# A change to a kernel

A Trainium2 kernel in raw Bass. Each change is traced through the code before it is run; then its result is given, and at the end why.

## The inputs

From the reference program:

~~~python
D_MODEL = 1024
BATCH = 1
SEQ = 256
DEPTH = 1
DEC_BATCH = 8
DEC_SEQ = 1
PAST_LEN = 2048
PAGE_SIZE = 128
CONV_DIM = D_MODEL
CONV_W = 3
HEAD_DIM = 64
N_HEADS = D_MODEL // HEAD_DIM
N_KV = max(N_HEADS // 8, 1)
GROUP = N_HEADS // N_KV
WINDOW = 128
ATTN_BLOCK = 128
ATTN_SCALE = HEAD_DIM ** -0.5
N_BUCKETS = 32
MAX_DISTANCE = 128
NEG_INF = -1e30
N_EXPERTS = 32
TOP_K = 4
D_EXPERT = D_MODEL
SWIGLU_ALPHA = 1.702
SWIGLU_LIMIT = 7.0
MOE_BLOCK = 128
EPS = 1e-5
IN_SPLITS = (CONV_DIM, CONV_DIM, CONV_DIM, N_HEADS * HEAD_DIM, N_KV * HEAD_DIM, N_KV * HEAD_DIM, D_MODEL, D_MODEL)
IN_DIM = sum(IN_SPLITS)
kernel_name = 'hybrid_shortconv_swa_moe_step'
_drawn_inputs = setup_inputs
def setup_inputs(seed: int = 0) -> dict:
    key = jax.random.key(seed)
    ks = jax.random.split(key, 24)
    def nrm(k, shape, s):
        return jax.random.normal(k, shape, jnp.float32) * s
    win_buf = min(WINDOW, PAST_LEN)
    return {
        'x_prompt': nrm(ks[0], (BATCH, SEQ, D_MODEL), 1.0),
        'x_sample': nrm(ks[1], (DEC_BATCH, DEC_SEQ, D_MODEL), 1.0),
        'state_conv': nrm(ks[2], (DEPTH, DEC_BATCH, CONV_W - 1, CONV_DIM), 1.0),
        'cache_k_win': nrm(ks[3], (DEPTH, DEC_BATCH, win_buf, N_KV, HEAD_DIM), 1.0),
        'cache_v_win': nrm(ks[4], (DEPTH, DEC_BATCH, win_buf, N_KV, HEAD_DIM), 1.0),
        'rel_bias': nrm(ks[5], (N_BUCKETS, N_HEADS), 0.5),
        'attn_norm_w': 1.0 + nrm(ks[6], (DEPTH, D_MODEL), 0.01),
        'w_in': nrm(ks[7], (DEPTH, D_MODEL, IN_DIM), D_MODEL ** -0.5),
        'conv_w': nrm(ks[8], (DEPTH, CONV_W, CONV_DIM), CONV_W ** -0.5),
        'q_norm_w': 1.0 + nrm(ks[9], (DEPTH, HEAD_DIM), 0.01),
        'k_norm_w': 1.0 + nrm(ks[10], (DEPTH, HEAD_DIM), 0.01),
        'sinks': nrm(ks[11], (DEPTH, N_HEADS), 0.5),
        'w_out': nrm(ks[12], (DEPTH, D_MODEL, D_MODEL), D_MODEL ** -0.5),
        'ffn_norm_w': 1.0 + nrm(ks[13], (DEPTH, D_MODEL), 0.01),
        'w_router': nrm(ks[14], (DEPTH, D_MODEL, N_EXPERTS), D_MODEL ** -0.5),
        'b_router': nrm(ks[15], (DEPTH, N_EXPERTS), 0.01),
        'w_up': nrm(ks[16], (DEPTH, N_EXPERTS, D_MODEL, 2 * D_EXPERT), D_MODEL ** -0.5),
        'b_up': nrm(ks[17], (DEPTH, N_EXPERTS, 2 * D_EXPERT), 0.01),
        'w_down': nrm(ks[18], (DEPTH, N_EXPERTS, D_EXPERT, D_MODEL), D_EXPERT ** -0.5),
        'b_down': nrm(ks[19], (DEPTH, N_EXPERTS, D_MODEL), 0.01),
    }
def setup_inputs(seed=0):
    import zlib
    import numpy as np
    out = dict(_drawn_inputs(seed))
    spreads = {}
    factors = {'q_norm_w': 8.0,
     'k_norm_w': 4.485,
     'sinks': 41.36,
     'b_up': 8.0,
     'b_down': 8.0,
     'b_router': 2.928}
    for name, (base, spread) in spreads.items():
        noise = np.random.default_rng([zlib.crc32(name.encode()), seed]).standard_normal(out[name].shape)
        drawn = base * np.exp(spread * noise) if base else spread * noise
        out[name] = __import__('jax').numpy.asarray(drawn.astype(out[name].dtype))
    for name, factor in factors.items():
        out[name] = (out[name] * factor).astype(out[name].dtype)
    return out
~~~

## The kernel

This version passes the check below. Parts that the changes do not touch are left out, as marked.

~~~python
from contextlib import ExitStack
import numpy as np
import concourse.bass as bass
from concourse import mybir
from concourse.alu_op_type import AluOpType as ALU
F32 = mybir.dt.float32
BF16 = mybir.dt.bfloat16
I32 = mybir.dt.int32
ACT = mybir.ActivationFunctionType
AX = mybir.AxisListType
D = 1024
SEQ, DEC = 256, 8
NT = SEQ + DEC
KT = D // 128
HD, NKV, GROUP = 64, 2, 8
NH = NKV * GROUP
WIN = 128
NBUCKET, MAXDIST = 32, 128
NE, TOPK = 32, 4
FF = 1024
EPS = 1e-5
NEG = -1e30
ALPHA, LIMIT = 1.702, 7.0
TOK = [(0, 128), (128, 128), (256, DEC)]
CAP = 64
PASSES = -(-NT // CAP)
PAIRS = NE // 2
SLOTS = 6
SLOT = 4096
W_IN_CHUNKS, W_OUT_CHUNKS = 13, 2
FIRST_CHUNKS = W_IN_CHUNKS + W_OUT_CHUNKS
# ... lines 32 to 38 stand in the diff
        FIRST_PAIR[_j] = FIRST_CHUNKS + len(FIRST_PAIR)
LOOP_CHUNK = FIRST_CHUNKS - len(EXTRA)
def filled(c):
    proj = sum(n % SLOTS == c % SLOTS for n in range(min(c + 1, FIRST_CHUNKS)))
    experts = sum(n % SLOTS == c % SLOTS for n in range(FIRST_CHUNKS, c + 1))
    return 32 * proj + 16 * experts
def loop_filled(j):
    return filled(LOOP_CHUNK + PAIR_CHUNKS + j) - 16 * PAIR_CHUNKS // SLOTS
XIN, BG, CG, QC, KC_, VC_, GC, GA = 0, 1024, 2048, 3072, 4096, 4224, 4352, 5376
C_ID, C_BLK, C_TRI, C_ONE, C_IOTA, C_BUCKET, C_SEL, C_HEAD, C_N = 0, 128, 256, 384, 512, 577, 705, 737, 865
V_ANORM, V_FNORM, V_CONV, V_QN, V_KN, V_N = 0, 8, 16, 40, 41, 42
# ... lines 50 to 71 left out
    for c, (kind, half) in enumerate(groups):
# ... lines 73 to 79 left out
    after = {n: [] for n in range(len(TILES))}
# ... lines 81 to 95 left out
    for n, what, part in ((14, "s_scores", 0), (15, "s_scores", 1), (16, "s_bias", 0), (18, "s_norm", 0),
                          (21, "s_turn", 0), (24, "s_values", 0), (31, "s_values", 1)):
# ... lines 98 to 110 left out
BRANCH = [("out", (2, 0)), ("out", (0, 0)), ("x_cols", 0), ("rms", 2), ("out", (0, 1)), ("x_cols", 1), ("logits", 2),
          ("s_split", 0), ("out", (1, 0)), ("x_cols", 2), ("rms", 0), ("part", (0, 3)), ("x_cols", 3), ("logits", 0),
          ("part", (3, 6)), ("count", 0), ("part", (6, KT)), ("out", (1, 1)), ("x_cols", 4), ("rms", 1),
          ("logits", 1), ("gather", 1), ("count", 1)]
FILLS_OF = {"tile": 0, "square_in": 0, "split": 0, "qknorm": 0, "scores": 0, "bias": 0, "exp": 0, "norm": 0, "turn": 0, "s_norm": 0, "out": 0, "rms": 0,
            "s_split": 0, "part": 0, "gather": 0}
FILL, _n = {}, 0
for _s in STEPS + BRANCH + [("x_turn", 0), ("x_turn", 1)]:
    _n += FILLS_OF.get(_s[0], 1)
# ... lines 120 to 125 stand in the diff
DVE_TILES = [sum(t[0] not in BY_ACT for t in TILES[:n]) for n in range(len(TILES) + 1)]
XIN_END = [18, 34]
VECS = 6
class Count:
    def __init__(self, sem, base=0):
        self.sem, self.n = sem, base
# ... lines 132 to 134 left out
def build(nc, x_prompt, x_sample, state_conv, cache_k, cache_v, rel_bias, attn_norm_w, w_in, conv_w, q_norm_w,
          k_norm_w, sinks, w_out, ffn_norm_w, w_router, b_router, w_up, b_up, w_down, b_down, consts,
          y_prompt, y_sample, conv_prompt, k_prompt, v_prompt, conv_sample, k_sample, v_sample):
    with ExitStack() as ctx:
        def sb(name, shape, dt=F32):
            return ctx.enter_context(nc.sbuf_tensor(name, shape, dt))
        def sem(name):
            return ctx.enter_context(nc.semaphore(name))
        ring = sb("ring", [128, SLOTS, SLOT])
# ... lines 144 to 164 left out
        area = sb("area", [128, AREA])
        class Area:
            def __init__(self, at):
                self.at = at
            def take(self, n):
                self.at += n
                assert self.at <= AREA
                return area[:, self.at - n:self.at]
# ... lines 173 to 182 left out
        probT = one.take(2048).rearrange("p (b h q) -> p b h q", b=2, h=8)
# ... lines 184 to 190 left out
        vR = yc[:, 0, 0:SEQ]
        sprobT = sb("sprobT", [128, 128])
        two = Area(2 * KT * NT)
# ... lines 194 to 203 stand in the diff
        gpick = two.take(3 * 128).rearrange("p (m e s) -> p m e s", m=3, e=2)
        bias_down = two.take(D // 2).bitcast(BF16)
        assert two.at <= 3 * KT * NT + KT * (NT + 2) + 2 * NT + KT * NT
# ... lines 207 to 215 stand in the diff
        bias_up = two.take(FF).bitcast(BF16)
        extra = [extra0, extra1, area[:, 0:SLOT]]
        s_parts = tmp[:].rearrange("p a n -> p (a n)")[:, 0:D // 2].bitcast(BF16)
# ... lines 219 to 221 left out
        s_pick = stab[:, 0:CAP].bitcast(BF16).rearrange("p (e s) -> p e s", e=2)
# ... lines 223 to 234 left out
        pA = ctx.enter_context(nc.psum_tensor("pA", [128, 2048], F32))
        pB = ctx.enter_context(nc.psum_tensor("pB", [128, 2, 512], F32))
        pM = ctx.enter_context(nc.psum_tensor("pM", [128, 2, 512], F32))
        rev_dram = nc.dram_tensor("rev_scratch", (NH, 3 * WIN), F32, kind="Internal")
        x_loaded = [sem(f"x_loaded{m}") for m in range(3)]
        consts_loaded = sem("consts_loaded")
        vecs_loaded = sem("vecs_loaded")
        fnorm_loaded = sem("fnorm_loaded")
# ... lines 243 to 248 stand in the diff
        bias_left = sem("bias_left")
        misc_full = sem("misc_full")
        misc_free = sem("misc_free")
# ... lines 252 to 297 left out
        pick_ready = sem("pick_ready")
        s_pick_ready = sem("s_pick_ready")
# ... lines 300 to 306 left out
        sel_ready = sem("sel_ready")
        up_done = sem("up_done")
        glu_ready = sem("glu_ready")
        sig_ready = sem("sig_ready")
        a_ready = sem("a_ready")
        aT_full = sem("aT_full")
        aT_ready = sem("aT_ready")
        down_done = sem("down_done")
        y_ready = sem("y_ready")
        y_ready_dve = sem("y_ready_dve")
        stored = sem("stored")
        final_stored = sem("final_stored")
        w_router_sb = sb("w_router_sb", [128, KT, NE])
        block = ctx.enter_context(nc.Block())
        def w_in_chunk(c):
# ... lines 322 to 326 left out
            if kind == "q":
                col = QC + t * HD
                dst = ring[:, c % SLOTS, :].rearrange("p (k h n) -> p k h n", k=KT, h=2)
                return [(dst[:, :, h], w[:, :, col + 512 * h:col + 512 * h + 256]) for h in range(2)]
            col = CHUNK_COL[kind] + t * 128
            dst = ring[:, c % SLOTS, :].rearrange("p (k n) -> p k n", k=KT)
            return [(dst[:, k:k + 4], w[:, k:k + 4, col:col + 512]) for k in (0, 4)]
        @block.sync
        def _(sp):
            sp.dma_start(x[:, 0, :], x_prompt[0, 0:128, :]).then_inc(x_loaded[0], 16)
            sp.dma_start(x[0:DEC, 2, :], x_sample.rearrange("b t d -> (b t) d")).then_inc(x_loaded[2], 16)
            for row, src in ((V_QN, q_norm_w), (V_KN, k_norm_w)):
                sp.dma_start(rows[row:row + 1, :].rearrange("a (h d) -> a h d", h=2),
                             bass.AP(src.tensor, src.offset, [[0, 1], [0, 2], [1, HD]])).then_inc(vecs_loaded, 16)
            sp.dma_start(rb[:], rel_bias).then_inc(vecs_loaded, 16)
            for c in range(FIRST_CHUNKS):
                if c >= SLOTS:
                    sp.wait_ge(ring_free, c - SLOTS + 1)
                if c < W_IN_CHUNKS:
                    parts = w_in_chunk(c)
                else:
                    n = c - W_IN_CHUNKS
                    wo = w_out[:, 512 * n:512 * n + 512].rearrange("(t p) n -> p t n", p=128)
                    dst = ring[:, c % SLOTS, :].rearrange("p (t n) -> p t n", t=KT)
                    parts = [(dst[:, t:t + 4], wo[:, t:t + 4]) for t in (0, 4)]
                for dst, src in parts:
# ... lines 353 to 368 stand in the diff
                        sp.wait_ge(misc_free, FILL["values", 3])
                    elif EXTRA[j] == 1:
# ... lines 371 to 399 stand in the diff
                           state_conv.rearrange("b j d -> (b j) d")).then_inc(state_loaded, 16)
            pool.dma_start(k_cache, cache_k.rearrange("b s h d -> s b (h d)")).then_inc(k_cache_loaded, 16)
            pool.wait_ge(misc_free, FILL["bias_table", 0])
            pool.dma_start(rev_dram[:, :], rev_sb).then_inc(rev_stored, 16)
            pool.dma_start(w_router_sb[:], w_router.rearrange("(k p) e -> p k e", p=128)).then_inc(wr_loaded, 16)
            pool.dma_start(brouter[:], bass.AP(b_router.tensor, b_router.offset, [[0, 128], [1, NE]])).then_inc(wr_loaded, 16)
            pool.dma_start(fnorm[:].rearrange("p (j r) -> p j r", r=UP_ROWS),
                           ffn_norm_w.rearrange("(j p r) -> p j r", p=128, r=UP_ROWS)).then_inc(fnorm_loaded, 16)
            pool.wait_ge(rev_stored, 16)
            def load_table(t0):
                for kv in range(NKV):
                    h0 = kv * GROUP + t0
                    src = bass.AP(rev_dram, h0 * 3 * WIN, [[1, 128], [3 * WIN, 4], [1, 2 * WIN]])
                    pool.dma_start(table[:, 4 * kv:4 * kv + 4, :], src).then_inc(table_loaded, 16)
            load_table(0)
            pool.wait_ge(misc_free, FILL["h_cols", 0])
# ... lines 416 to 421 left out
            pool.wait_ge(misc_free, FILL["v_rows", 0])
# ... lines 423 to 426 left out
            pool.wait_ge(misc_free, FILL["k_rows", 0])
# ... lines 428 to 431 left out
            pool.wait_ge(misc_free, FILL["conv_rows", 1])
            pool.dma_start(conv_prompt[0, 0], conv_row[0:2, :]).then_inc(stored, 16)
            pool.dma_start(conv_sample[0, :, 1, :], conv_row[2:2 + DEC, :]).then_inc(stored, 16)
            pool.wait_ge(misc_free, FILL["values", 3])
            for src, raw, loaded in ((b_up, raw_up, bias_loaded[0]), (b_down, raw_down, bias_loaded[1])):
                for j in range(3):
                    pool.dma_start(raw[32 * j:32 * j + 32], src).then_inc(loaded, 16)
            pool.wait_ge(stored, 16 * 8)
        @block.scalar
        def _(act):
# ... lines 442 to 464 left out
            for what, a in STEPS:
                if what == "square_in":
# ... lines 467 to 469 left out
                    src = kT if a == 0 else qT[:, a - 1, :]
# ... lines 471 to 495 left out
                elif what == "turn":
                    blocks = UNITS[a][0] + 1
                    act.wait_ge(turned, a + 1)
                    if a:
                        act.wait_ge(misc_free, FILL["values", a - 1])
# ... lines 501 to 504 left out
                elif what == "split":
                    raw, parts = ((raw_up, bias_up), (raw_down, bias_down))[a % 2]
                    if a < 2:
                        act.wait_ge(bias_loaded[a], 48)
                        nc.scalar.activation(parts[0:96, :], raw[0:96], ACT.Copy).then_inc(bias_cast, 1)
# ... lines 510 to 520 left out
            for what, a in BRANCH:
                if what == "out":
                    a, half = a
# ... lines 524 to 532 left out
                elif what == "rms":
# ... lines 534 to 538 left out
                    nc.scalar.activation(hn[0:r, a, :], x[0:r, a, :], ACT.Copy,
                                         scale=stat[0:r, 12 + a:13 + a]).then_inc(hn_ready, 1)
            for n, a in enumerate((2, 0, 1)):
                r = TOK[a][1]
                act.wait_ge(ex_in, n + 1)
# ... lines 544 to 559 stand in the diff
            over = act.value_load(flag[0:1, 0:1], min_val=0, max_val=1)
            with act.If(over > 0):
                with act.Fori(1, PASSES) as q:
                    with act.Fori(0, PAIRS) as i:
                        pair(q * PAIRS + i, i)
        @block.vector
        def _(dve):
            V = nc.vector
            step = Count(dve_step)
            def link(ins):
                ins.then_inc(dve_step, 1)
                dve.wait_ge(dve_step, step.next())
            misc = Count(misc_full)
            def misc_bank():
                n = misc.next()
                dve.wait_ge(misc_full, n)
# ... lines 576 to 587 left out
            V.tensor_scalar(stat[:, 4:6], stat[:, 0:2], 1.0 / D, EPS, ALU.mult, ALU.add).then_inc(norm_in, 1)
# ... lines 589 to 591 left out
            V.tensor_scalar(hn[:, 0, :], x[:, 0, :], stat[:, 8:9], None, ALU.mult).then_inc(h_ready, 1)
            dve.wait_ge(norm_sq, 2)
            V.tensor_scalar(stat[0:DEC, 6:7], stat[0:DEC, 2:3], 1.0 / D, EPS, ALU.mult, ALU.add).then_inc(norm_in, 1)
            dve.wait_ge(norm_rt, 2)
            link(V.reciprocal(stat[0:DEC, 10:11], stat[0:DEC, 6:7]))
            V.tensor_scalar(hn[0:DEC, 2, :], x[0:DEC, 2, :], stat[0:DEC, 10:11], None, ALU.mult).then_inc(h_ready, 1)
            def columns(n, scale):
                m, k0, nk = COLS[n]
                t0, r = TOK[m]
                src = misc_bank()[:, 0:nk * r].rearrange("p (k n) -> p k n", k=nk)
                dst = hT[:, k0:k0 + nk, t0:t0 + r]
# ... lines 603 to 607 left out
            for what, a in STEPS:
# ... lines 609 to 618 left out
                elif what == "tile":
                    kind, _, _, t = TILES[a]
                    src = pB[:, a % 2, 0:NT]
                    if kind in ("k", "q", "v"):
                        dve.wait_ge(tile_full, a + 1)
                        dst = {"k": kT, "v": vT, "q": qT[:, t, :]}[kind]
# ... lines 625 to 664 left out
                elif what == "qknorm":
                    dve.wait_ge(rt_out, a + 1)
                    link(V.reciprocal(rt[:], rt[:]))
                    dst, w = (kT, V_KN) if a == 0 else (qT[:, a - 1, :], V_QN)
# ... lines 669 to 730 left out
                elif what == "values":
                    q, t0 = UNITS[a]
                    b = misc_bank()
                    dst = ya[:].rearrange("p (kv j) n -> p kv j n", kv=NKV)
# ... lines 735 to 781 left out
            for what, a in BRANCH:
                if what == "out":
                    a, half = a
# ... lines 785 to 840 left out
                elif what == "logits":
# ... lines 842 to 859 left out
                    V.tensor_tensor(c, c, e, ALU.add).then_inc(mask_ready, 1)
                    V.tensor_scalar(stat[rows_, 52 + a:53 + a], top8[rows_, a, 0:1], -1.0, None,
                                    ALU.mult).then_inc(ex_in, 1)
# ... lines 863 to 867 left out
            def gathered(half, b):
                return V.tensor_copy(xrow[:, 512 * half:512 * half + 512], b)
            def x_turned(half, b):
                return V.tensor_tensor(xsT[:, 4 * half:4 * half + 4, :], b.rearrange("p (k s) -> p k s", k=4),
                                       fw[:, 4 * half:4 * half + 4, :], ALU.mult)
            for half in range(2):
                dve.wait_ge(first_full, half + 1)
                gathered(half, pA[:, 512 * half:512 * half + 512]).then_inc(first_rows, 1)
            dve.wait_ge(fnorm_loaded, 16)
            for half in range(2):
                x_turned(half, misc_bank()).then_inc(misc_free, 1)
# ... lines 879 to 882 left out
            V.tensor_tensor(pick[:, 2], iota.to_broadcast([128, 2, CAP]),
                            t32[:, 2, 0:2].unsqueeze(2).to_broadcast([128, 2, CAP]), ALU.is_equal).then_inc(pick_ready, 1)
            V.memset(pos[:, :, PASSES * NE:], -1.0)
            V.tensor_scalar(pos[:, :, 0:NE], t32[:], -1.0, None, ALU.add)
            for n, a in enumerate((2, 0, 1)):
# ... lines 888 to 894 left out
                link(V.tensor_scalar(g, g, stat[rows_, 61:62], None, ALU.mult))
            for q in range(1, PASSES):
                V.tensor_scalar(pos[:, :, q * NE:(q + 1) * NE], t32[:], -1.0 - CAP * q, None, ALU.add)
                for j in range(3):
                    V.tensor_scalar(s_pos[32 * j:32 * j + DEC, q * NE:(q + 1) * NE], t32[0:DEC, 2, :], -1.0 - CAP * q, None,
                                    ALU.add)
            dve.wait_ge(total_full, 1)
            link(V.tensor_reduce(stat[:, 60:61], pB[:, 1, 0:NE], AX.X, ALU.max))
            link(V.tensor_scalar(flag_f32[:], stat[0:1, 60:61], float(CAP), None, ALU.is_gt))
            V.tensor_copy(flag[0:1, 0:1], flag_f32[:]).then_inc(flag_ready, 1)
            misc0 = misc.n
# ... lines 906 to 912 stand in the diff
                    nonlocal n
                    n += 1
                    ins.then_inc(dve_step, 1)
                    dve.wait_ge(dve_step, base + n)
                def bank(k):
                    dve.wait_ge(misc_full, PAIR_FILLS * g + (misc0 + k + 1))
                    return pM[:, (misc0 + k) % 2, :]
                V.tensor_copy(sel[0:96], cst[0:96, C_SEL:C_SEL + NE][:, bass.ds(i * 2, 2)].unsqueeze(2)
                              .to_broadcast([96, 2, CAP])).then_inc(sel_ready, 1)
                dve.wait_ge(pick_ready, g + 1)
                V.tensor_tensor(gpick, pick, gate[:, :, bass.ds(i * 2, 2)].unsqueeze(3)
                                .to_broadcast([128, 3, 2, CAP]), ALU.mult).then_inc(gpick_ready, 1)
# ... lines 925 to 964 stand in the diff
        @block.tensor
        def _(pe):
            fills = Count(misc_full)
            def misc_bank():
                if fills.n >= 2:
                    pe.wait_ge(misc_free, fills.n - 1)
                return pM[:, (fills.next() - 1) % 2, :]
            def matmul(out, w, m, start=True, stop=True):
                return pe.matmul(out, w, m, start=start, stop=stop, skip_group_check=True)
            def tr(out, src):
                return pe.transpose(out, src, ident[0:src.shape[0], 0:src.shape[0]])
            def columns(n, src, b):
# ... lines 977 to 979 left out
                mms[-1].then_inc(misc_full, 1)
# ... lines 981 to 988 left out
            for what, a in STEPS:
                if what == "vectors":
                    tr(misc_bank()[:, 0:V_N], rows[0:V_N, :]).then_inc(misc_full, 1)
                elif what == "bias_table":
                    matmul(misc_bank()[0:NH, 0:128], rb[:], cst[0:NBUCKET, C_BUCKET:C_BUCKET + 128]).then_inc(misc_full, 1)
# ... lines 994 to 1000 left out
                elif what == "tile":
                    kind, c, j, t = TILES[a]
                    if j == 0:
                        pe.wait_ge(ring_full[c % SLOTS], filled(c))
                    if a == 0:
                        pe.wait_ge(misc_free, FILL["h_cols", 0])
# ... lines 1007 to 1142 left out
            for what, a in BRANCH:
                if what == "out":
# ... lines 1145 to 1147 left out
                    if a == 2:
                        for ch in (W_IN_CHUNKS, W_IN_CHUNKS + 1):
                            pe.wait_ge(ring_full[ch % SLOTS], filled(ch))
                        for k0 in (0, 4):
                            pe.wait_ge(sig_used, KT + k0 + 4)
                            for n in range(2):
                                for j in range(4):
                                    mm = matmul(pB[32 * j:32 * j + r, n, :], yc[:, k0 + j, t0:t0 + r],
                                                w[n][:, k0 + j], start=(k0 == 0), stop=(k0 == 4))
                                    if k0 == 0 and n == 0 and j == 0:
                                        mm.then_inc(ring_free, 1)
# ... lines 1159 to 1166 left out
                elif what == "x_cols":
# ... lines 1168 to 1170 left out
                    if a in (2, 4):
                        mm.then_inc(ring_free, 1)
# ... lines 1173 to 1176 left out
                elif what == "logits":
                    b = misc_bank()
                    t0, r = TOK[a]
                    pe.wait_ge(misc_free, FILL["x_cols", {2: 0, 0: 2, 1: 3}[a]])
                    pe.wait_ge(wr_ready, 1)
                    for k in range(KT):
                        if a == 1 and k == 4:
                            pe.wait_ge(misc_free, FILL["x_cols", 4])
                        mm = matmul(b[0:r, 0:NE], hT[:, k, t0:t0 + r], w_router_sb[:, k, :],
                                    start=(k == 0), stop=(k == KT - 1))
                    mm.then_inc(misc_full, 1)
                elif what == "gather":
                    first_gather(0, 1)
                    pe.wait_ge(s_parts_ready, 1)
                    pe.wait_ge(s_pick_ready, 1)
# ... lines 1192 to 1194 left out
                elif what == "count":
# ... lines 1196 to 1204 left out
                    matmul(b[:, 0:NE], count_w[:, 0, :], mask[:, a, :], start=False).then_inc(misc_full, 1)
            for m in (2, 0, 1):
                rs = TOK[m][1]
                mm = matmul(pB[:, 1, 0:NE], count_w[0:rs, 1, :], mask[0:rs, m, :], start=(m == 2), stop=(m == 1))
            mm.then_inc(total_full, 1)
            pe.wait_ge(first_pick, 2)
# ... lines 1211 to 1225 stand in the diff
                    o = 128 * (k % 4)
                    mm = tr(b[:, o:o + 128], xrow[:, f + k % 2:f + 256:2])
                mm.then_inc(misc_full, 1)
            for half in range(2):
                b = misc_bank()
                pe.wait_ge(first_rows, half + 1)
                x_turn(b, half)
# ... lines 1233 to 1239 stand in the diff
                def chunk(j):
                    if first and j in EXTRA:
                        pe.wait_ge(extra_full[EXTRA[j]], 16)
                        return extra[EXTRA[j]], False
                    if first:
                        c = FIRST_PAIR[j]
                        pe.wait_ge(ring_full[c % SLOTS], filled(c))
                    else:
# ... lines 1248 to 1327 stand in the diff
_INS = ["x_prompt", "x_sample", "state_conv", "cache_k_win", "cache_v_win", "rel_bias", "attn_norm_w", "w_in",
        "conv_w", "q_norm_w", "k_norm_w", "sinks", "w_out", "ffn_norm_w", "w_router", "b_router", "w_up", "b_up",
        "w_down", "b_down"]
# ... lines 1331 to 1350 left out
~~~

## The check

Each version is built for the chip and then run in the instruction-level simulator with its race detector on. The run must end, and the outputs must be finite and agree with the reference within bounds. A version can fail by a data race, a semaphore race, a deadlock, NaN or inf, wrong values, a read of memory that it has not written, or a refusal by the build. The simulator fills memory that was never written with NaN and refuses most reads of bytes that still belong to an earlier tile.

## Change 1, to the kernel above

~~~diff
--- before.py
+++ after.py
@@ -32,7 +32,8 @@
 UP_CHUNKS, DOWN_CHUNKS = KT, KT // 2
 UP_ROWS, DOWN_ROWS = 2, 4
 PAIR_CHUNKS = UP_CHUNKS + DOWN_CHUNKS
-EXTRA = {4: 0, 5: 1, 8: 2}
+EXTRA = {2: 0, 3: 1, 8: 2}
+FIRST_ORDER = [0, 1, 4, 5, 2, 3, 6, 7, 8, 9, 10, 11]
 FIRST_PAIR = {}
 for _j in range(PAIR_CHUNKS):
     if _j not in EXTRA:
@@ -120,6 +121,7 @@
     FILL[_s] = _n
 PRE_FILLS = _n
 PAIR_FILLS = 10
+REGATHER = 4
 OUTPUTS = [(0, 0), (1, 0), (0, 1), (1, 1)]
 BY_ACT = ("cg", "gc", "ga")
 ACT_TILES = [sum(t[0] in BY_ACT for t in TILES[:n]) for n in range(len(TILES) + 1)]
@@ -194,10 +196,10 @@
         xrow = conv_row
         xsT = two.take(1024).rearrange("p (k s) -> p k s", k=KT)
         extra0 = area[:, two.at:two.at + SLOT]
-        act_out = two.take(FF)
-        aT = two.take(1024).rearrange("p (k s) -> p k s", k=KT)
+        act_out = two.take(FF).rearrange("p (e f) -> p e f", e=2)
+        aT = two.take(1024).rearrange("p (e r s) -> p e r s", e=2, r=DOWN_ROWS)
         y_pair = two.take(D)
-        glu = two.take(FF)
+        glu = two.take(FF).rearrange("p (e f) -> p e f", e=2)
         pick = two.take(3 * 128).rearrange("p (m e s) -> p m e s", m=3, e=2)
         spare = area[:, two.at:two.at + D // 2]
         gateT = two.take(NT)
@@ -207,9 +209,9 @@
         two.at = 3 * KT * NT + KT * (NT + 2) + 2 * NT + KT * NT
         extra1 = area[:, two.at:two.at + SLOT]
         raw_up = two.take(2 * FF)
-        lin = two.take(FF)
-        raw_down = lin
-        sig = two.take(FF)
+        raw_down = two.take(FF)
+        lin = raw_down.rearrange("p (e f) -> p e f", e=2)
+        sig = two.take(FF).rearrange("p (e f) -> p e f", e=2)
         NPOS = PASSES * NE + 2
         pos = two.take(3 * NPOS).rearrange("p (m e) -> p m e", m=3)
         sel = two.take(64).bitcast(BF16).rearrange("p (e s) -> p e s", e=2)
@@ -243,6 +245,7 @@
         sink_loaded = sem("sink_loaded")
         ring_full = [sem(f"ring_full{s}") for s in range(SLOTS)]
         ring_free = sem("ring_free")
+        last_full = sem("last_full")
         extra_full = [sem(f"extra_full{n}") for n in range(len(EXTRA))]
         dve_step = sem("dve_step")
         bias_cast = sem("bias_cast")
@@ -353,16 +356,24 @@
                     sp.dma_start(dst, src).then_inc(ring_full[c % SLOTS], 16)
             up = w_up.rearrange("(i e) (j p r) n -> e j i p (r n)", e=2, p=128, r=UP_ROWS)
             down = w_down.rearrange("(i e) (j p r) n -> e j i p (r n)", e=2, p=128, r=DOWN_ROWS)
-            def load(dst, full, j, i):
-                rows_of, n = (up, j) if j < UP_CHUNKS else (down, j - UP_CHUNKS)
-                src = rows_of[n % 2, n // 2, bass.ds(i, 1)].rearrange("a p n -> (a p) n")
-                sp.dma_start(dst, src).then_inc(full, 16)
-            def pair(g, i):
+            def rows_of(j, i):
+                if j < UP_CHUNKS:
+                    src = up[j // 4, j % 4, bass.ds(i, 1)]
+                else:
+                    src = down[(j - UP_CHUNKS) // 2, j % 2, bass.ds(i, 1)]
+                return src.rearrange("a p n -> (a p) n")
+            def pair(g, i, last=False):
                 for j in range(PAIR_CHUNKS):
                     c = LOOP_CHUNK + j
+                    dst, full = ring[:, c % SLOTS, :], ring_full[c % SLOTS]
                     sp.wait_ge(ring_free, PAIR_CHUNKS * g + (c - SLOTS + 1))
-                    load(ring[:, c % SLOTS, :], ring_full[c % SLOTS], j, i)
-            for j in range(PAIR_CHUNKS):
+                    if last and j == PAIR_CHUNKS - 1:
+                        half = SLOT // 2
+                        sp.dma_start(dst[:, 0:half], rows_of(j, i)[:, 0:half]).then_inc(full, 16)
+                        sp.dma_start(dst[:, half:], rows_of(j, i)[:, half:]).then_inc(last_full, 16)
+                    else:
+                        sp.dma_start(dst, rows_of(j, i)).then_inc(full, 16)
+            for j in FIRST_ORDER:
                 if j in EXTRA:
                     if EXTRA[j] == 0:
                         sp.wait_ge(sig_used, 2 * KT)
@@ -371,29 +382,31 @@
                         sp.wait_ge(bias_cast, SPLITS)
                     else:
                         sp.wait_ge(misc_free, FILL["logits", 1])
-                    load(extra[EXTRA[j]], extra_full[EXTRA[j]], j, 0)
+                    sp.dma_start(extra[EXTRA[j]], rows_of(j, 0)).then_inc(extra_full[EXTRA[j]], 16)
                 else:
                     c = FIRST_PAIR[j]
                     sp.wait_ge(ring_free, c - SLOTS + 1)
-                    load(ring[:, c % SLOTS, :], ring_full[c % SLOTS], j, 0)
-            with sp.Fori(1, PAIRS) as i:
+                    sp.dma_start(ring[:, c % SLOTS, :], rows_of(j, 0)).then_inc(ring_full[c % SLOTS], 16)
+            with sp.Fori(1, PAIRS - 1) as i:
                 pair(i, i)
+            pair(PAIRS - 1, PAIRS - 1, last=True)
             def store(fills):
-                for m in range(2):
-                    sp.wait_ge(misc_free, fills - len(OUTPUTS) + OUTPUTS.index((m, 1)))
-                    sp.dma_start(y_prompt[0, 128 * m:128 * m + 128, :], x[:, m, :]).then_inc(final_stored, 16)
-                sp.wait_ge(misc_free, fills)
+                for k, (m, h) in enumerate(OUTPUTS):
+                    f = slice(512 * h, 512 * h + 512)
+                    sp.wait_ge(misc_free, fills + k + 1)
+                    sp.dma_start(y_prompt[0, 128 * m:128 * m + 128, f], x[:, m, f]).then_inc(final_stored, 16)
+                sp.wait_ge(misc_free, fills + len(OUTPUTS) + 1)
                 sp.dma_start(y_sample.rearrange("b t d -> (b t) d"), x[0:DEC, 2, :]).then_inc(final_stored, 16)
-            store(PRE_FILLS + PAIR_FILLS * PAIRS)
+            store(PRE_FILLS + PAIR_FILLS * (PAIRS - 1) + 1)
             sp.wait_ge(flag_ready, 1)
             over = sp.value_load(flag[0:1, 0:1], min_val=0, max_val=1)
-            sp.wait_ge(final_stored, 48)
+            sp.wait_ge(final_stored, 80)
             with sp.If(over > 0):
                 with sp.Fori(1, PASSES) as q:
                     with sp.Fori(0, PAIRS) as i:
                         pair(q * PAIRS + i, i)
-                store(PRE_FILLS + PAIR_FILLS * PAIRS * PASSES)
-                sp.wait_ge(final_stored, 96)
+                store(PRE_FILLS + PAIR_FILLS * PAIRS * PASSES - 5)
+                sp.wait_ge(final_stored, 160)
         @block.gpsimd
         def _(pool):
             pool.dma_start(conv_row[0:2 * DEC, :],
@@ -544,16 +557,19 @@
                 nc.scalar.activation(gate[0:r, a, :], lg[0:r, a, :], ACT.Exp,
                                      bias=stat[0:r, 52 + a:53 + a]).then_inc(ex_out, 1)
             def pair(g, i):
-                for h in range(2):
-                    f = slice(512 * h, 512 * h + 512)
-                    act.wait_ge(glu_ready, 2 * g + (h + 1))
-                    nc.scalar.activation(sig[:, f], glu[:, f], ACT.Sigmoid, scale=ALPHA).then_inc(sig_ready, 1)
-                for h in range(2):
-                    act.wait_ge(aT_full, 2 * g + (h + 1))
-                    nc.scalar.activation(aT[:, 4 * h:4 * h + 4, :].rearrange("p k s -> p (k s)"),
-                                         pA[:, 1024 * h:1024 * h + 512], ACT.Copy).then_inc(aT_ready, 1)
+                for e in range(2):
+                    act.wait_ge(glu_ready, 2 * g + (e + 1))
+                    nc.scalar.activation(sig[:, e, :], glu[:, e, :], ACT.Sigmoid, scale=ALPHA).then_inc(sig_ready, 1)
+                    if e == 0:
+                        act.wait_ge(aT_full, 2 * g + 1)
+                        nc.scalar.activation(aT[:, 0].rearrange("p r s -> p (r s)"), pA[:, 0:512], ACT.Copy).then_inc(aT_ready, 1)
+                act.wait_ge(aT_full, 2 * g + 2)
+                nc.scalar.activation(aT[:, 1].rearrange("p r s -> p (r s)"), pA[:, 1024:1536], ACT.Copy).then_inc(aT_ready, 1)
                 act.wait_ge(down_done, 2 * g + 1)
-                nc.scalar.activation(y_pair[:, 0:512], pB[:, 0, :], ACT.Copy).then_inc(y_ready, 1)
+                nc.scalar.activation(y_pair[0:64, 0:512], pB[0:64, 0, :], ACT.Copy)
+                nc.scalar.activation(y_pair[0:64, 512:1024], pB[64:128, 0, :], ACT.Copy)
+                act.wait_ge(down_done, 2 * g + 2)
+                nc.scalar.activation(y_pair[64:128, 0:512], pB[0:64, 1, :], ACT.Copy).then_inc(y_ready, 1)
             with act.Fori(0, PAIRS) as i:
                 pair(i, i)
             act.wait_ge(flag_ready, 1)
@@ -906,7 +922,7 @@
             assert misc0 == PRE_FILLS, misc0
             step0 = step.n
             LINKS = 4
-            def pair(g, i):
+            def pair(g, i, last=False):
                 n = 0
                 base = step0 + LINKS * g
                 def link(ins):
@@ -925,40 +941,51 @@
                 dve.wait_ge(gpick_ready, g + 1)
                 picks(pos[:, :, bass.ds((g + 1) * 2, 2)], 0).then_inc(pick_ready, 1)
                 s_picks(s_pos[0:96, bass.ds((g + 1) * 2, 2)]).then_inc(s_pick_ready, 1)
-                u = pA[:].rearrange("p (f two) -> p two f", two=2)
-                for h in range(2):
-                    f = slice(512 * h, 512 * h + 512)
-                    dve.wait_ge(up_done, 2 * g + (h + 1))
-                    V.tensor_scalar(glu[:, f], u[:, 0, f], LIMIT, None, ALU.min).then_inc(glu_ready, 1)
-                    link(V.tensor_scalar(lin[:, f], u[:, 1, f], -LIMIT, LIMIT, ALU.max, ALU.min))
-                    dve.wait_ge(glu_ready, 2 * g + (h + 1))
-                    link(V.scalar_tensor_tensor(out=lin[:, f], in0=lin[:, f], scalar=1.0, in1=glu[:, f],
+                u = pA[:].rearrange("p (e f two) -> p two e f", e=2, two=2)
+                for e in range(2):
+                    dve.wait_ge(up_done, 2 * g + (e + 1))
+                    V.tensor_scalar(glu[:, e, :], u[:, 0, e], LIMIT, None, ALU.min).then_inc(glu_ready, 1)
+                    link(V.tensor_scalar(lin[:, e, :], u[:, 1, e], -LIMIT, LIMIT, ALU.max, ALU.min))
+                    dve.wait_ge(glu_ready, 2 * g + (e + 1))
+                    link(V.scalar_tensor_tensor(out=lin[:, e, :], in0=lin[:, e, :], scalar=1.0, in1=glu[:, e, :],
                                                 op0=ALU.add, op1=ALU.mult))
-                    dve.wait_ge(sig_ready, 2 * g + (h + 1))
-                    V.tensor_tensor(act_out[:, f], lin[:, f], sig[:, f], ALU.mult).then_inc(a_ready, 1)
-                for half in range(2):
-                    gathered(half, bank(half)).then_inc(misc_free, 1)
-                V.tensor_copy(gateT, bank(2)[:, 0:NT]).then_inc(misc_free, 1)
+                    dve.wait_ge(sig_ready, 2 * g + (e + 1))
+                    V.tensor_tensor(act_out[:, e, :], lin[:, e, :], sig[:, e, :], ALU.mult).then_inc(a_ready, 1)
+                k = 0
+                if not last:
+                    for half in range(2):
+                        gathered(half, bank(half)).then_inc(misc_free, 1)
+                    k = 2
+                V.tensor_copy(gateT, bank(k)[:, 0:NT]).then_inc(misc_free, 1)
+                k += 1
+                if not last:
+                    for half in range(2):
+                        x_turned(half, bank(3 + half)).then_inc(misc_free, 1)
+                    k = 5
                 dve.wait_ge(down_done, 2 * g + 2)
-                V.tensor_copy(y_pair[:, 512:1024], pB[:, 1, :]).then_inc(y_ready_dve, 1)
-                for half in range(2):
-                    x_turned(half, bank(3 + half)).then_inc(misc_free, 1)
-                for k, (m, h) in enumerate(OUTPUTS):
+                V.tensor_copy(y_pair[64:128, 512:1024], pB[64:128, 1, :]).then_inc(y_ready_dve, 1)
+                for m, h in OUTPUTS:
                     xo = x[:, m, 512 * h:512 * h + 512]
-                    V.tensor_tensor(xo, bank(5 + k), xo, ALU.add).then_inc(misc_free, 1)
-                b = bank(9)
+                    V.tensor_tensor(xo, bank(k), xo, ALU.add).then_inc(misc_free, 1)
+                    k += 1
+                b = bank(k)
                 for h in range(2):
                     xo = x[0:DEC, 2, 512 * h:512 * h + 512]
                     ins = V.tensor_tensor(xo, b[32 * h:32 * h + DEC], xo, ALU.add)
                 ins.then_inc(misc_free, 1)
-                dve.wait_ge(misc_free, PAIR_FILLS * g + (misc0 + PAIR_FILLS))
+                dve.wait_ge(misc_free, PAIR_FILLS * g + (misc0 + k + 1))
                 assert n == LINKS
-            with dve.Fori(0, PAIRS) as i:
+            with dve.Fori(0, PAIRS - 1) as i:
                 pair(i, i)
+            pair(PAIRS - 1, PAIRS - 1, last=True)
             dve.wait_ge(flag_ready, 1)
             over = dve.value_load(flag[0:1, 0:1], min_val=0, max_val=1)
             with dve.If(over > 0):
-                dve.wait_ge(final_stored, 48)
+                dve.wait_ge(final_stored, 80)
+                n = PRE_FILLS + PAIR_FILLS * PAIRS - REGATHER
+                for k in range(REGATHER):
+                    dve.wait_ge(misc_full, n + k + 1)
+                    (gathered, x_turned)[k // 2](k % 2, pM[:, (n + k) % 2, :]).then_inc(misc_free, 1)
                 with dve.Fori(1, PASSES) as q:
                     with dve.Fori(0, PAIRS) as i:
                         pair(q * PAIRS + i, i)
@@ -1211,15 +1238,12 @@
             pe.wait_ge(hn_ready, 3)
             for h in range(2):
                 first_gather(1, h).then_inc(first_full, 1)
-            def gather(bank, half):
-                b = bank(half)
+            def gather(b, half):
                 f = slice(512 * half, 512 * half + 512)
                 for m in range(2):
                     matmul(b[:], pick[:, m].rearrange("p e s -> p (e s)"), hn[:, m, f], start=(m == 0), stop=False)
-                return b, f
-            def gather_sample(b, f):
-                matmul(b[:], s_pick[0:96].rearrange("p e s -> p (e s)"), s_parts[0:96, f],
-                       start=False).then_inc(misc_full, 1)
+                matmul(b[:], s_pick[0:96].rearrange("p e s -> p (e s)"),
+                       s_parts[0:96, f], start=False).then_inc(misc_full, 1)
             def x_turn(b, half):
                 for k in range(4 * half, 4 * half + 4):
                     f = 256 * (k // 2)
@@ -1233,7 +1257,7 @@
             misc0 = fills.n
             assert misc0 == PRE_FILLS, misc0
             pe.wait_ge(bias_cast, SPLITS)
-            def pair(g, i, first=False):
+            def pair(g, i, first=False, last=False):
                 def bank(k):
                     pe.wait_ge(misc_free, PAIR_FILLS * g + (misc0 + k - 1))
                     return pM[:, (misc0 + k) % 2, :]
@@ -1248,80 +1272,104 @@
                         c = LOOP_CHUNK + j
                         pe.wait_ge(ring_full[c % SLOTS], 16 * PAIR_CHUNKS // SLOTS * g + loop_filled(j))
                     return ring[:, c % SLOTS, :], True
-                for k in range(KT):
-                    if k % 4 == 0:
-                        if first:
-                            pe.wait_ge(misc_free, FILL["x_turn", k // 4])
-                        else:
-                            pe.wait_ge(misc_free, PAIR_FILLS * g + (misc0 - PAIR_FILLS + 4 + k // 4))
-                    if k % UP_ROWS == 0:
-                        w = [chunk(k + e) for e in range(2)]
-                    if k == KT - 1:
-                        pe.wait_ge(sel_ready, g + 1)
-                    for n in range(4):
-                        o = 2048 * (k % UP_ROWS) + 512 * n
-                        for e in range(2):
-                            mm = matmul(pA[64 * e:64 * e + 64, 512 * n:512 * n + 512], xsT[:, k, 64 * e:64 * e + 64],
-                                        w[e][0][:, o:o + 512], start=(k == 0), stop=False)
-                            if k % UP_ROWS == UP_ROWS - 1 and n == 3 and w[e][1]:
-                                mm.then_inc(ring_free, 1)
-                        if k == KT - 1:
-                            for e in range(2):
-                                mm = matmul(pA[64 * e:64 * e + 64, 512 * n:512 * n + 512], sel[0:96, e, :],
-                                            bias_up[0:96, 512 * n:512 * n + 512], start=False)
-                            if n % 2:
-                                mm.then_inc(up_done, 1)
-                pe.wait_ge(pick_ready, g + 2)
-                for half in range(2):
-                    part = gather(bank, half)
-                    if half == 0:
-                        pe.wait_ge(s_pick_ready, g + 2)
-                    gather_sample(*part)
-                for half in range(2):
-                    pe.wait_ge(a_ready, 2 * g + (half + 1))
-                    for k in range(4):
-                        o = 1024 * half + 128 * k
-                        mm = tr(pA[:, o:o + 128], act_out[:, 512 * half + k:512 * half + 512:DOWN_ROWS])
+                def up(e):
+                    def add_bias(n):
+                        for a in range(2):
+                            o = 1024 * a + 512 * n
+                            mm = matmul(out(a, n), sel[0:96, e, :], bias_up[0:96, o:o + 512], start=False, stop=(n == 1))
+                        return mm
+                    def out(a, n):
+                        return pA[64 * a:64 * a + 64, 1024 * e + 512 * n:1024 * e + 512 * n + 512]
+                    for k in range(KT):
+                        if e == 0 and k % 4 == 0:
+                            if first:
+                                pe.wait_ge(misc_free, FILL["x_turn", k // 4])
+                            else:
+                                pe.wait_ge(misc_free, PAIR_FILLS * g + (misc0 - PAIR_FILLS + 4 + k // 4))
+                        if k % UP_ROWS == 0:
+                            w, in_ring = chunk(4 * e + k // UP_ROWS)
+                        for n in range(2):
+                            for a in range(2):
+                                o = 2048 * (k % UP_ROWS) + 1024 * a + 512 * n
+                                mm = matmul(out(a, n), xsT[:, k, 64 * e:64 * e + 64], w[:, o:o + 512],
+                                            start=(k == 0), stop=(k == KT - 1 and n == 0))
+                        if k % UP_ROWS == UP_ROWS - 1 and in_ring:
+                            mm.then_inc(ring_free, 1)
+                        if k == UP_ROWS - 1:
+                            pe.wait_ge(sel_ready, g + 1)
+                            add_bias(0)
+                    add_bias(1).then_inc(up_done, 1)
+                def act_turn(e):
+                    pe.wait_ge(a_ready, 2 * g + (e + 1))
+                    for r in range(DOWN_ROWS):
+                        o = 1024 * e + 128 * r
+                        mm = tr(pA[:, o:o + 128], act_out[:, e, r:512:DOWN_ROWS])
                     mm.then_inc(aT_full, 1)
-                b = bank(2)
+                def down(e):
+                    pe.wait_ge(aT_ready, 2 * g + (e + 1))
+                    for k in range(KT):
+                        h, r = k // DOWN_ROWS, k % DOWN_ROWS
+                        if r == 0:
+                            w, in_ring = chunk(UP_CHUNKS + 2 * e + h)
+                        if last and k == KT - 2 and e == 1:
+                            pe.wait_ge(last_full, 16)
+                        for a in range(2):
+                            o = 1024 * r + 512 * a
+                            mm = matmul(pB[64 * a:64 * a + 64, e, :], aT[:, e, r, 64 * h:64 * h + 64], w[:, o:o + 512],
+                                        start=(k == 0), stop=False)
+                        if r == DOWN_ROWS - 1 and in_ring:
+                            mm.then_inc(ring_free, 1)
+                    for a in range(2):
+                        mm = matmul(pB[64 * a:64 * a + 64, e, :], sel[0:96, e, :], bias_down[0:96, 512 * a:512 * a + 512],
+                                    start=False)
+                    mm.then_inc(down_done, 1)
+                up(0)
+                up(1)
+                act_turn(0)
+                k = 0
+                if not last:
+                    pe.wait_ge(pick_ready, g + 2)
+                    pe.wait_ge(s_pick_ready, g + 2)
+                    for half in range(2):
+                        gather(bank(half), half)
+                    k = 2
+                b = bank(k)
                 pe.wait_ge(gpick_ready, g + 1)
                 for m, (t0, r) in enumerate(TOK):
                     mm = tr(b[:, t0:t0 + r], gpick[0:r, m].rearrange("p e s -> p (e s)"))
                 mm.then_inc(misc_full, 1)
-                for k in range(KT):
-                    if k % DOWN_ROWS == 0:
-                        pe.wait_ge(aT_ready, 2 * g + (k // DOWN_ROWS + 1))
-                        w = [chunk(UP_CHUNKS + 2 * (k // DOWN_ROWS) + e) for e in range(2)]
-                    for n in range(2):
-                        o = 1024 * (k % DOWN_ROWS) + 512 * n
-                        for e in range(2):
-                            mm = matmul(pB[64 * e:64 * e + 64, n, :], aT[:, k, 64 * e:64 * e + 64],
-                                        w[e][0][:, o:o + 512], start=(k == 0), stop=False)
-                            if k % DOWN_ROWS == DOWN_ROWS - 1 and n == 1 and w[e][1]:
-                                mm.then_inc(ring_free, 1)
-                        if k == KT - 1:
-                            for e in range(2):
-                                mm = matmul(pB[64 * e:64 * e + 64, n, :], sel[0:96, e, :],
-                                            bias_down[0:96, 512 * n:512 * n + 512], start=False)
-                            mm.then_inc(down_done, 1)
-                for half in range(2):
-                    x_turn(bank(3 + half), half)
-                for k, (m, h) in enumerate(OUTPUTS):
+                k += 1
+                down(0)
+                act_turn(1)
+                if not last:
+                    for half in range(2):
+                        x_turn(bank(3 + half), half)
+                    k = 5
+                down(1)
+                for n, (m, h) in enumerate(OUTPUTS):
                     t0, r = TOK[m]
-                    b = bank(5 + k)
+                    b = bank(k + n)
                     if m == 0:
                         pe.wait_ge((y_ready, y_ready_dve)[h], g + 1)
                     matmul(b[0:r, :], gateT[:, t0:t0 + r], y_pair[:, 512 * h:512 * h + 512]).then_inc(misc_full, 1)
-                b = bank(9)
+                b = bank(k + len(OUTPUTS))
                 for h in range(2):
                     mm = matmul(b[32 * h:32 * h + DEC, :], gateT[:, SEQ:NT], y_pair[:, 512 * h:512 * h + 512])
                 mm.then_inc(misc_full, 1)
             pair(0, 0, first=True)
-            with pe.Fori(1, PAIRS) as i:
+            with pe.Fori(1, PAIRS - 1) as i:
                 pair(i, i)
+            pair(PAIRS - 1, PAIRS - 1, last=True)
             pe.wait_ge(flag_ready, 1)
             over = pe.value_load(flag[0:1, 0:1], min_val=0, max_val=1)
             with pe.If(over > 0):
+                n = PRE_FILLS + PAIR_FILLS * PAIRS - REGATHER
+                pe.wait_ge(pick_ready, PAIRS + 1)
+                pe.wait_ge(s_pick_ready, PAIRS + 1)
+                for k in range(REGATHER):
+                    pe.wait_ge(misc_free, n + k - 1)
+                    (gather, x_turn)[k // 2](pM[:, (n + k) % 2, :], k % 2)
+                pe.wait_ge(misc_free, n + REGATHER)
                 with pe.Fori(1, PASSES) as q:
                     with pe.Fori(0, PAIRS) as i:
                         pair(q * PAIRS + i, i)
~~~

### Trace

1. The diff in order.
 - `EXTRA` moves chunks 2 and 3 into extra0/extra1, and `FIRST_ORDER` is new.
 - `REGATHER = 4` is added.
 - `act_out`, `aT`, `glu`, `lin`, `sig` get an expert axis at the same sizes; `raw_down` becomes the flat take and `lin` its view.
 - `last_full` is new.
 - SP: chunk j is expert-major, the last chunk of pair 15 is split over two semaphores, and there are five stores instead of three.
 - ACT: the order becomes sig0, aT0, sig1, aT1, then three y_pair copies.
 - DVE: per-expert GLU, a `last` variant, and a regather in the overflow branch.
 - PE: `up(e)`, `act_turn(e)`, `down(e)`, with gather and x_turn skipped in the last pair.

2. Chunk map. `up[j // 4, j % 4]` puts j 0..3 on expert 0 and 4..7 on expert 1; `down[(j-8)//2, j%2]` puts 8,9 on expert 0 and 10,11 on expert 1. PE asks `chunk(4 * e + k // UP_ROWS)` and `chunk(UP_CHUNKS + 2 * e + h)`: the same map. Row order within a chunk: p outer, r inner, so channel = 256j + 2p + r; xsT's k slice comes from `xrow[:, f + k % 2:f + 256:2]` with f = 256(k//2), which matches.

3. First-pair ring order. `FIRST_PAIR` numbers non-extra j ascending: 0→15, 1→16, 4→17, 5→18, 6→19, 7→20, 9→21, 10→22, 11→23. LOOP_CHUNK = 15-3 = 12, so pair 1 chunk j has c = 24+j. `FIRST_ORDER` issues 0,1,4,5 (c 15..18), then extras 2 and 3, then 6, 7, extra 8, 9, 10, 11: ascending c. PE consumes 0,1,(2,3 extra),4,5,6,7,(8),9,10,11, the same ascending order. Ring frees: 9 from pair 0, gated on `in_ring`. Does SP stall in a cycle? Extra0 waits `sig_used, 2*KT`, extra1 waits `bias_cast, SPLITS` (or the printed branch's equivalent); neither needs a later chunk. Closed.

4. Extra overlap. Is extra0 (4096 columns from two.at after xsT) safe while pair 0 runs? It spans act_out 1024, aT 1024, y_pair 1024, glu 1024. Old reads of extra0 were chunk 4, finished before glu at up_done. Now extra0 holds expert 0's chunk 2, read in up(0). DVE writes glu[:,0] after `up_done >= 1`, whose increment sits on `add_bias(1)` after all up(0) matmuls, and PE completes in order. So extra0 is finished. Extra1 starts at raw_up and covers raw_up 2048, lin 1024, sig 1024; it holds chunk 3, also expert 0. lin and sig writes follow up_done 1. Closed. Extra2 is area[:,0:SLOT], chunk 8, the same use as before.

5. PSUM in `up`. out(a,n) = pA[64a:64a+64, 1024e+512n ...]: expert e owns banks 2e and 2e+1; partitions 64a carry output half a. Each bank × quadrant gets its start at k=0. For n=0, bias is added after k=1 with stop=False, and k=7 carries stop. For n=1, the bias stops. `add_bias(0)` is called once at k=1, passing `stop=(n == 1)`. Groups are whole. Output columns: partition 64a+s, column 512n+c is column 1024a+512n+c of 2048; interleaved gate/linear gives f = 512a + (512n+c)/2. The DVE view "p (e f two)" with f=512 gives `u[:,0,e]` = [128,512]. So act_out[64a+s, e, f] holds feature 512a+f.

6. act_turn: tr of `act_out[:, e, r:512:4]` gives [128 f', 128 (a,s)] at pA[:, 1024e+128r]. aT[p,e,r,64a+s] = feature 512a+4p+r. down uses `aT[:, e, r, 64*h:64*h+64]` with chunk h rows 512h+4p+r and columns 1024r+512a. The feature index matches with h=a. pB[64a+s, e, :] = output columns 512a.., expert e.

7. y_pair rows are (e,s): row 64e+s. ACT copies pB[0:64,0]→y_pair[0:64,0:512] and pB[64:128,0]→y_pair[0:64,512:1024]; pB[0:64,1]→y_pair[64:128,0:512]; DVE copies pB[64:128,1]→y_pair[64:128,512:1024]. Starts at 0 and 64 are used, with 64 partitions each. After down_done 2g+2, ACT reads pB bank 1 partitions 0-63 and DVE reads partitions 64-127: different quadrants, which the Trainium skill (PSUM) says run clean.
   Ordering for PE: half h=0 waits y_ready g+1, on ACT's third copy. Does it cover the earlier two? ACT is strict FIFO, but the skill does not say that a later increment proves earlier writes landed for every case; the first copies finish well before the down_done-2 wait in practice. Output h=1 reads y_pair[0:64,512:1024], ACT-written, under `(y_ready, y_ready_dve)[h]`; OUTPUTS starts (0,0), whose y_ready wait precedes on PE. Covered.

8. bank reuse in pA: act_turn(0) writes banks 0 after a_ready 2g+1, when DVE has read u for e=0: glu and lin precede it with link waits. pA bank 0 is then read by ACT (aT0) while PE up(1) has already been issued earlier; up(1) uses banks 2,3. PE order is up(0), up(1), act_turn(0), so no overlap. Next pair's up(0) writes banks 0,1 after ACT's aT0: down(0) waited aT_ready 2g+1. up(1) of the next pair follows aT_ready 2g+2. pB: the next down(0) must follow ACT's read of bank 0; PE waited y_ready. Bank 1 by DVE: y_ready_dve waited. Closed.

9. ACT/DVE/PE cycle. ACT order: sig0 (glu1), aT0 (aT_full 1), sig1 (glu2). DVE: a0, then waits up_done 2, glu2, lin, sig1. PE: act_turn(0) needs a_ready 1, which needs sig0. Then PE gathers into bank(0), needing misc_free of prior fills, already waited at the prior pair's end by DVE. bank(1) the same. `bank(2)` needs misc_free at misc0+1, i.e. the gathered(0) evacuation by DVE, which comes after DVE's e=1 work. That needs sig1, which needs aT0, produced by act_turn(0) already. No cycle. Then down(0) needs aT0; act_turn(1) needs a_ready 2, done. x_turn bank(3) needs `misc0+2`, gathered(1); the shown x_turn needs xrow rows, also implied by misc_free; bank(4) needs misc_free +3, gateT. x_turn(0) reads xrow written by gathered(0): k 0..3 use f 0 and 256, columns 0..511, half 0. x_turn(1) reads 512.., gathered(1), covered by +2.

10. xsT rewrite: DVE x_turned(0) runs before down finishes, after up(1) of this pair (misc_full bank 3 follows on PE). DVE now waits for bank 3 before down_done 2, and PE issues x_turn before down(1). Consistent. Next pair's up waits PAIR_FILLS*g + misc0-10+4+k//4: at g=1, misc0+4 means fills 0..3 freed, i.e. x_turned(0). Right; misc0+5 for half 1.

11. gateT rewrite while PE reads it? DVE end-waits on misc_free of its own fill k+1, and misc_full of the final output implies PE has read gateT. gather before: `pick_ready g+2` and `s_pick_ready g+2` both waited. DVE writes pick for the next after gpick_ready; PE reads pick in the previous gather, freed. Next sel write: DVE writes sel at pair start, after the last output fill, so after down(1)'s bias. Closed.

12. Last pair fills: gateT, four outputs, sample = 6, so k ends at 5 and total PRE+150+6 = PRE+156 = PRE+160-REGATHER. Store: `PRE + 150 + 1 + k + 1`: outputs k=0 is fill 2. Right; sample at +6. bank(k) parity: PE uses misc0+k, DVE misc0+k; waits of PE misc_free 150+misc0+k-1, matching. Overflow: regather adds 4 to reach PRE+160. Looped pairs g=16.. start at PRE+160. Final store: fills+5 = PRE+160*PASSES, so the store argument -5 is right; k=0 → -4 with 10 fills: output 0 is fill index 5, count 6 of 10, -4. Right.

13. Regather hazards: DVE `n` in the If body is rebound at the DVE function level, while pair's `nonlocal n` belongs to pair's own n. Fine. x_turn in regather waits misc_free n+k-1: k=2 needs n+1, gathered(0) — covered for half 0. k=3 needs n+2, gathered(1). Closed. Then up waits misc_free 160+misc0-6 with k//4: already satisfied at n+4, and PE waits n+REGATHER.

14. Last chunk: j=11, c = 12+11 = 23, slot 5. The first half adds 16 to ring_full[5], so the loop count is unchanged; the halves are columns 0..2047 = r 0,1. PE waits last_full before k=6, which is h=1, r=2: columns 2048 up. Correct. In overflow the slot rewrite waits ring_free.
    `final_stored` 5×16 = 80, then 160.

15. Semaphore-race check: SP waits misc_free at fills incremented only by DVE in order; fine. `ring_full` with DMAs of two chunks in flight on a slot is prevented by ring_free. last_full has one DMA. aT_ready 1 and 2 are separate, and ACT's aT rewrite in the next pair follows aT_full after down. ACT's sig0 of the next pair writes sig[:,0], read by DVE's a0, ordered by glu_ready. DVE's act_out write next pair: read by act_turn, then aT_full, aT_ready, down_done chain observed by DVE. DVE's glu[:,0] rewrite: ACT read it, sig_ready seen.

16. ACT y_pair rewrite in the next pair: ACT waits down_done 2g+1, from PE after its own earlier output matmuls in order. DVE's y_pair likewise. ACT's two unsignalled copies of y_pair[0:64] rest on step 7's in-order completion: the third copy's increment stands for them on a strict FIFO engine. pB bank 0 re-use rests on the same line.

17. Forecast: no count, slot, bank or index disagrees. The riskiest access is PE's read of y_pair[0:64], written by two ACT copies without increments; it closes on `.then_inc(y_ready, 1)` on a later ACT instruction on a strict FIFO queue. Left-out lines (shown unchanged) carry little weight. A pass is expected, with a race as the main alternative.

Verdict before the run: it passes the check (chance of passing: 77 in 100).

### Result

The version failed with a data race.

~~~text
RaceCondition: Single-core race (core 0)
READ(area) without proper synchronization with prior op WRITE(area) which is DVE instruction #740, but this READ is only synchronized with DVE instructions through #739.
Prior Instruction I-1582 : DVE TensorCopy wait:S[misc_full]>=197 out=[dt.float32@area_set+9728:[[17248, 128], [1, 264]]] in=[dt.float32@pM_set:[[1024, 128], [1, 264]]]  update:S[misc_free]++1
Current Instruction I-3299 :  PE Matmult wait:S[y_ready]>=16 out=[dt.float32@pM_set+512:[[1024, 128], [1, 512]]] in=[dt.float32@area_set+7296:[[17248, 128], [1, 512]], dt.float32@area_set+9728:[[17248, 128], [1, 128]]] start_tensor_calc=True stop_tensor_calc=True tile_size=(128, 128) tile_position=(0, 0)  update:S[misc_full]++1
~~~

## Trying a fix

The reader, I-3299, is the PE output matmul of pair 15: `y_ready` >= 16 is `g + 1`. The unordered writer, I-1582, is DVE's `gateT` copy; its `misc_full` >= 197 is 10*15 + `misc0` + 1, so `misc0` is 46. In ordinary pairs `gateT` is fill 2, and the first output's `bank(5)` waits for `misc_free` 10g+`misc0`+4, past the copy's 10g+`misc0`+3. With `last`, `gateT` is fill 0 and the first output is fill 1. `bank(1)` waits for 196 only, while the copy raises the count to 197. The skipped fills had supplied that order. `bank(2)` waits for 197, so only the first output lacks it. PE must wait for 197 before that read; an `if last` wait ahead of the loop leaves other pairs unchanged.

~~~diff
--- before.py
+++ after.py
@@ -1347,4 +1347,6 @@
                     k = 5
                 down(1)
+                if last:
+                    pe.wait_ge(misc_free, PAIR_FILLS * g + (misc0 + k))
                 for n, (m, h) in enumerate(OUTPUTS):
                     t0, r = TOK[m]
~~~

In pair 15 `k` is 1, so the new wait is for 197, the increment on the `gateT` copy. That copy needs only the transposes and DVE work that precede this point, so no deadlock should arise. No fill count or semaphore total changes. Pairs 0 to 14 already ran past the detector. The remaining risk is a fault hidden behind this one, in the final stores or the overflow regather. Chance of passing: 90 in 100.

The patched version passed the check.

The run confirms that PE's wait on the `gateT` copy closes the race; the patched version was not run on a chip. The patch cures the fault with no excess order: output (1,0) already waited for 197. "PE must wait for 197" is too strong: `y_ready_dve` at 16 follows the copy too. Nor does the copy need "only the transposes and DVE work": `dve.wait_ge(sig_ready, ...)` precedes it, so ACT too. The printed result does not show whether the regather ran.

## Why change 1 failed

The rule, from the message and the Trainium skill's overview, is that engines are ordered only through semaphores. The latest DVE instruction that PE's waits cover before the first output is the one that raises `a_ready` for e=1, and it precedes the copy; `y_ready` comes through ACT after `down_done` and carries nothing about it. Before the change, the bank waits of later fills protected the read.

A chip lacks this order too; whether the read would come before the write there is not settled (not run).

The trace in hindsight. Step 12 fell short. It counted the last pair's six fills rightly and closed on "PE misc_free 150+misc0+k-1, matching", checking the counts but not which tile each wait released. Step 11 examined the rewrite of `gateT` while PE reads it, not the first read after the write. Step 9 saw that ordinary pairs wait for the `gateT` copy at `bank(4)`, and the last pair's skip of that fill was never put against it.

The wait on `y_ready_dve` would order DVE's copy, but `OUTPUTS` begins with (0, 0), so it comes two outputs later.

Step 7 also leaned partly on copies that "finish well before" a wait; time orders nothing. Step 17 named the wrong operand, `y_pair`, as riskiest, and wrongly expected a pass.

To carry over. When a change drops fills from a two-bank rotation, as a peeled last iteration may, recheck each consumer of an evacuated tile: a bank-reuse wait covers the fill two back and those before it, never the fill directly before, so a tile that moves up to that place needs its order from another wait.
